# A change to a kernel

A Trainium2 kernel in raw Bass. Each change is traced through the code before it is run; then its result is given, and at the end why.

## The inputs

From the reference program:

~~~python
D_MODEL = 1024
BATCH = 1
SEQ = 128
DEPTH = 1
DEC_BATCH = 1
DEC_SEQ = 2048
PAST_LEN = 256
GRID_W = 64
MIX_POOL = D_MODEL // 2
POOL_WINDOWS = (2, 4, 8, 16)
N_POOL_GROUPS = len(POOL_WINDOWS)
POOL_GROUP_CH = MIX_POOL // N_POOL_GROUPS
SSD_INNER = D_MODEL - MIX_POOL
SSD_HEAD_DIM = 64
SSD_HEADS = SSD_INNER // SSD_HEAD_DIM
SSD_GROUPS = 2
SSD_STATE = 128
CONV_K = 5
CHUNK = 128
CONV_DIM = SSD_INNER + 2 * SSD_GROUPS * SSD_STATE
D_IN_PROJ = MIX_POOL + SSD_INNER + CONV_DIM + 2 * SSD_HEADS
N_EXPERTS = 16
EXPERT_FF = D_MODEL
CAPACITY_FACTOR = 2
N_MOD = 6
POS_BASE = 10000.0
EPS = 1e-6
kernel_name = 'hybrid_pool_ssd_ec_diffusion_step'
~~~

The reference program's inputs, by name, type and shape:

~~~text
x_prompt: float32 [1, 128, 1024]
x_sample: float32 [1, 2048, 1024]
state_ssm_fwd: float32 [1, 1, 8, 64, 128]
state_ssm_bwd: float32 [1, 1, 8, 64, 128]
c: float32 [1, 1024]
c_ctx: float32 [1024]
norm_mix_g: float32 [1, 1024]
w_ada: float32 [1, 1024, 6144]
b_ada: float32 [1, 6144]
w_in: float32 [1, 1024, 2064]
pool_w: float32 [1, 4, 128, 128]
pool_scale: float32 [1, 512]
conv_w: float32 [1, 5, 1024]
conv_b: float32 [1, 1024]
a_log_fwd: float32 [1, 8]
a_log_bwd: float32 [1, 8]
dt_bias_fwd: float32 [1, 8]
dt_bias_bwd: float32 [1, 8]
d_skip: float32 [1, 8]
ssm_norm_g: float32 [1, 512]
w_out: float32 [1, 1024, 1024]
norm_ffn_g: float32 [1, 1024]
w_router: float32 [1, 1024, 16]
w_gate: float32 [1, 16, 1024, 1024]
w_up: float32 [1, 16, 1024, 1024]
w_down: float32 [1, 16, 1024, 1024]
final_norm_g: float32 [1024]
~~~

## The kernel

This version passes the check below. Parts that the changes do not touch are left out, as marked.

~~~python
from contextlib import ExitStack
import numpy as np
import concourse.bass as bass
from concourse import mybir
F32 = mybir.dt.float32
F32R = mybir.dt.float32r
BF16 = mybir.dt.bfloat16
I32 = mybir.dt.int32
U32 = mybir.dt.uint32
ALU = mybir.AluOpType
ACT = mybir.ActivationFunctionType
AX_X = mybir.AxisListType.X
P = 128
D = 1024
KD = D // P
CTX, LAT = 128, 2048
T = CTX + LAT
NT = T // P
GRID_W = 64
MOD_T = 6 * KD
MIXC = 16
H, HD, NS = 8, 64, 128
HH = 2 * H
NE = 16
CAP_L, CAP_C = 2 * LAT // NE, 2 * CTX // NE
ROWS = CAP_L + CAP_C
# ... lines 27 to 32 left out
C_LAT, C_CTX, G_MIX, G_FFN, G_FIN, G_SSM, S_POOL, B_CONV, W_CONV = 0, 8, 16, 24, 32, 40, 44, 48, 56
NCOL = 96
R_DTB, R_ALOG, R_DSKIP, R_EDGE = 0, 16, 32, 40
NROW = 40 + 64
SH_A, SC_A, G_A, SH_M, SC_M, G_M = (n * KD for n in range(6))
# ... lines 38 to 67 left out
class Chain:
# ... lines 69 to 78 left out
    def link(self, ins):
        self.n += 1
        ins.then_inc(self.sem, 1)
        self.eng.wait_ge(self.sem, self.base + self.n)
# ... lines 83 to 88 left out
class Kit:
# ... lines 90 to 92 left out
    def sb(self, name, shape, dt=F32):
        return self.ctx.enter_context(self.nc.sbuf_tensor(f"{self.stage}_{name}", shape, dt))
    def ps(self, name, shape, dt=F32):
# ... lines 96 to 107 left out
    nc.all_engine_barrier()
    Kit.used.clear()
def tile_cols(i):
# ... lines 111 to 116 stand in the diff
CHUNKS = [(P * (CHUNK_LAST[m] + 1 - n), P * n) for m, n in enumerate(CHUNK_TILES)]
NM = len(CHUNKS)
def pieces(t0, n):
    if t0 < CTX:
        return [(0, CTX - t0, U_CTX + t0), (CTX - t0, n - (CTX - t0), U_LAT)]
    return [(0, n, U_LAT + t0 - CTX)]
# ... lines 123 to 140 left out
def early_group(m, q):
    return NM * 0 + 4 * m + q
def steady_group(j, m):
    return 4 * NM + NM * j + m
def bank_of(s):
    r = s - 4 * NM
    if 0 <= r < NM * Z_AT:
        return (5, 6, 7, 0)[r % 4]
    return 5 + s % 3 if r < 0 else (7, 6)[r % 2]
def bank_before(s):
    for r in range(s - 1, -1, -1):
        if bank_of(r) == bank_of(s):
# ... lines 153 to 159 stand in the diff
            turned += 1
        for q in range(4):
            events.append(("product", m, q))
            if q == 2:
                events.append(("dt_turn", m))
            if m + 1 < NM and turned < NT and turned <= CHUNK_LAST[m + 1] + 1:
# ... lines 166 to 171 stand in the diff
        bada, scond = k.sb("bada", [P, MOD_T]), k.sb("scond", [P, KD, STRIP])
        sel_dt = k.sb("sel_dt", [2 * HH, HH])
        stat = k.sb("stat", [P, 2, 4])
        sel = stat[:, :, 3]
# ... lines 176 to 189 left out
        dtraw = shared("dtraw", [P, KD, 2 * HH])
        dtw = k.sb("dtw", [P, KD, 2 * HH], F32R)
        u = k.sb("u", [P, 2, UW])
        zst = k.sb("zst", [P, 512])
        with ExitStack() as early:
            ke = Kit(nc, early, "early")
            xin, xn = ke.sb("xin", [P, 2, D]), ke.sb("xn", [P, 2, D])
# ... lines 197 to 203 stand in the diff
            hb, xb, tmp = kb.sb("hb", [P, NB_H, 512]), kb.sb("xb", [P, NB_X, 6, P]), kb.sb("tmp", [P, 512])
        acc = k.sb("acc", [P, 2, UW])
        g.kept_at = nc.sbuf_base
        g.dec, g.nacum, g.v_acum, g.wend = (k.sb(n, [P, NT, HH]) for n in ("dec", "nacum", "v_acum", "wend"))
        k.sb("gap", [P, 5632 - UW * 2 - 4 * NT * HH])
        hhi = k.sb("hhi", [P, KD, T], F32R)
        ht = shared("ht", [P, KD, T])
        hlo = k.sb("hlo", [P, KD, T], F32R)
        ps = k.ps("ps", [P, 8, 512])
        ps_t = [ps[:, 2 * b:2 * b + 2, :].rearrange("p a (k n) -> p (a k) n", n=P) for b in range(2)]
        ps_cols, ps_bada, ps_row = ps[:, 2, 0:NCOL], ps[:, 2, 128:128 + MOD_T], ps[:, 2, 256:256 + NROW]
        ps_dt = ps[:, 4, 0:NT * HH]
        ps_block, ps_mod = ps[:, 4, :], ps[:, 3, 0:8].rearrange("p (m w) -> p m w", w=2)
        ps_sums = [ps[:, 1, o:o + NT * H].rearrange("p (i h) -> p i h", h=H) for o in (0, 256)]
        ps_tot = ps[:, 2, 0:NT * HH].rearrange("p (i h) -> p i h", h=HH)
        ps_x, ps_b, ps_s = ps[:, 1:3, :], (ps[:, 0, 0:256], ps[:, 5, 0:256]), ps[:, 3:5, :]
        def sems(*names):
            return [k.sem(n) for n in names]
        vectors_loaded, consts_made, ones_made, turned, cols_copied, cond_ready, sel_made = sems(
            "vectors_loaded", "consts_made", "ones_made", "turned", "cols_copied", "cond_ready", "sel_made")
        wa_loaded = k.sems("wa_loaded", NB_FIRST)
        block_done, block_copied, mod_turned, mod_chain = sems("block_done", "block_copied", "mod_turned", "mod_chain")
# ... lines 226 to 228 left out
        pos_added, ssq_done, std_done, rstd_done, xn_done, xt_done = sems(
            "pos_added", "ssq_done", "std_done", "rstd_done", "xn_done", "xt_done")
        ht_act, ht_dve, hi_done, lo_done = sems("ht_act", "ht_dve", "hi_done", "lo_done")
        dtw_loaded, w_loaded = k.sem("dtw_loaded"), k.sems("w_loaded", 3)
        whi_done, wlo_done = k.sems("whi_done", 4), k.sems("wlo_done", 4)
        macro_done, u_done, dt_turned, dt_copied = sems("macro_done", "u_done", "dt_turned", "dt_copied")
        z_stored = k.dma_sem("z_stored")
# ... lines 236 to 250 left out
        w_in = io["w_in"][0].rearrange("(k p) n -> p k n", p=P)
        w_ada = io["w_ada"][0].rearrange("(k p) n -> p k n", p=P)
        mixed = io["mixed"]
        x_lat, x_ctx = io["x_sample"][0], io["x_prompt"][0]
        vecs = [
            (pack[C_LAT:C_LAT + 8, :], io["c"][0].rearrange("(r p) -> r p", p=P)),
            (pack[C_CTX:C_CTX + 8, :], io["c_ctx"].rearrange("(r p) -> r p", p=P)),
            (pack[G_MIX:G_MIX + 8, :], io["norm_mix_g"][0].rearrange("(r p) -> r p", p=P)),
# ... lines 259 to 266 left out
            (row[:, 16:24], io["a_log_fwd"]), (row[:, 24:32], io["a_log_bwd"]),
            (row[:, 32:40], io["d_skip"]), (row[:, 40:104], io["edge_inv"]),
# ... lines 269 to 274 stand in the diff
        def w_count(j):
            return 2 + j // 2
        @block.sync
        def _(sp):
            for dst_v, src in vecs:
                sp.dma_start(dst_v, src).then_inc(vectors_loaded, 16)
            def load_pos(i):
# ... lines 282 to 284 left out
                for n in range(2):
                    r = 2 * (i - 1) + n
                    src = io["pos_row"][r:r + 1, :].broadcast_to([GRID_W, 512])
# ... lines 288 to 300 left out
            def load_w(buf, col):
                sp.dma_start(wraw[buf][:, :, :], w_in[:, :, col:col + P]).then_inc(w_loaded[buf], 16)
            load_x(0)
            for n in range(2):
                sp.dma_start(pcol[GRID_W * n:GRID_W * n + GRID_W, :], io["pos_col"]).then_inc(pcol_loaded, 16)
            load_x(1)
# ... lines 307 to 314 stand in the diff
            for i in range(4, NT):
                load_x(i)
            half = 0
            def load_half():
# ... lines 319 to 323 left out
                else:
                    sp.wait_ge(macro_done, 4 * NM)
                n, part = NB_FIRST + half // 2, half % 2
                sp.dma_start(whalf[:, :, :], w_ada[:, 4 * part:4 * part + 4, 512 * n:512 * n + 512]).then_inc(half_loaded, 16)
                half += 1
            def load_column(j):
                if j < 2:
                    sp.wait_ge(macro_done, early_group(NM - 1, 1 + j) + 1)
# ... lines 332 to 356 left out
            for at in GAPS:
# ... lines 358 to 364 left out
                if j == NS_COL - 1:
                    t0, n1 = CHUNKS[m]
                    sp.wait_ge(u_done, steady_group(j, m) + 1)
                    for po, pn, uo in pieces(t0, n1):
                        sp.dma_start(mixed[slot_of("z", 3), :, t0 + po:t0 + po + pn], u[:, 0, uo:uo + pn]).then_inc(z3_stored, 16)
# ... lines 370 to 373 left out
        def _(pool):
            pool.memset(g.ident[:, :], 0.0).then_inc(ones_made, 1)
# ... lines 376 to 378 left out
            pool.memset(scond[:, :, :], 0.0).then_inc(ones_made, 1)
            pool.wait_ge(ones_made, 5)
            pool.affine_select(out=g.ident[:, :], in_=g.ident[:, :], compare_op=ALU.not_equal, fill=1.0,
                               base=0, pattern=[[-1, P]], channel_multiplier=1).then_inc(consts_made, 1)
            pool.affine_select(out=g.tri_le[:, :], in_=g.ones[:, :], compare_op=ALU.is_ge, fill=0.0,
                               base=0, pattern=[[1, P]], channel_multiplier=-1).then_inc(consts_made, 1)
            pool.affine_select(out=g.tri_ge[:, :], in_=g.ones[:, :], compare_op=ALU.is_ge, fill=0.0,
                               base=0, pattern=[[-1, P]], channel_multiplier=1).then_inc(consts_made, 1)
            for b in range(2):
                for lo, hi in ((0, U_CTX), (U_CTX + CTX, U_LAT), (U_END, UW)):
                    pool.memset(u[:, b, lo:hi], 0.0).then_inc(pads_zero, 1)
            def store_x(i):
                b = i % 2
                pool.wait_ge(x_loaded[b], 16 * (i // 2) + 16)
                pool.wait_ge(pos_loaded[b], 32 * ((i + 1) // 2))
                pool.tensor_tensor(xin[:, b, 0:512], xin[:, b, 0:512], prow[:, b, :], ALU.add).then_inc(row_added, 1)
# ... lines 395 to 416 stand in the diff
                slot = slot_of(kind, n)
                pool.dma_start(mixed[slot, :, 0:CTX], src[:, b, U_CTX:U_CTX + CTX]).then_inc(sem, 16)
                pool.dma_start(mixed[slot, :, CTX:T], src[:, b, U_LAT:U_END]).then_inc(sem, 16)
# ... lines 420 to 423 left out
            def load_piece(x):
                t0, n = CHUNKS[x]
                if x:
                    pool.wait_ge(late_stored, 16 * x)
                pool.dma_start(zst[:, 0:n], mixed[4, :, t0:t0 + n]).then_inc(z_back, 16)
            def store_piece(x):
                t0, n = CHUNKS[x]
                pool.wait_ge(z_silu, x + 1)
                pool.dma_start(mixed[4, :, t0:t0 + n], zst[:, 0:n]).then_inc(late_stored, 16)
            pool.wait_ge(row_turned, NB - NB_FIRST)
            pool.wait_ge(z_stored, 16 * (NM + 1))
            load_piece(0)
            store("z", 1, 0, u, u_stored[0], (u_done, steady_group(Z_AT, NM)))
# ... lines 437 to 442 left out
            store("z", 2, 1, u, u_stored[1], (u_done, steady_group(Z_AT + 1, NM)))
# ... lines 444 to 448 left out
                pool.wait_ge(acc_stored[b], 32 * 6)
            g.mixed_stored = [(z_stored, 16 * (NM + 1)), (u_stored[0], 32), (z3_stored, 16 * (NM + 1)), (u_stored[1], 32),
# ... lines 451 to 466 stand in the diff
                r = bank_before(s)
                if r is not None:
                    pe.wait_ge(u_done, r + 1)
                out = bank_of(s)
                if buf is None:
                    for kk in range(KD):
                        for q, h in enumerate((hhi, hlo)):
                            mm = pe.matmul(ps[0:2 * HH, out, 0:n], dtw[:, kk, :], h[:, kk, t0:t0 + n],
                                           start=(kk == 0 and q == 0), stop=(kk == KD - 1 and q == 1))
                else:
                    for kk in range(KD):
                        for q, (wt, h) in enumerate(((whi, hhi), (whi, hlo), (wlo, hhi))):
                            mm = pe.matmul(ps[:, out, 0:n], wt[buf][:, kk, :], h[:, kk, t0:t0 + n],
                                           start=(kk == 0 and q == 0), stop=(kk == KD - 1 and q == 2))
                mm.then_inc(macro_done, 1)
            def dt_turn(m):
                pe.wait_ge(sel_made, 2)
                pe.wait_ge(u_done, early_group(m, 0) + 1)
                for q in range(CHUNK_TILES[m]):
                    i = CHUNKS[m][0] // P + q
                    mm = pe.matmul(ps_dt[:, HH * i:HH * i + HH], zst[0:2 * HH, P * q:P * q + P], sel_dt[:, :],
                                   start=True, stop=True)
                mm.then_inc(dt_turned, 1)
            def mod_half(h):
# ... lines 491 to 495 left out
                for kk in range(4):
                    mm = pe.matmul(ps_block[STRIP * kk:STRIP * kk + STRIP, :], scond[:, 4 * (h % 2) + kk, :], whalf[:, kk, :],
# ... lines 498 to 506 stand in the diff
                if n:
                    pe.wait_ge(mod_added, n)
                for m in range(4):
                    tr = pe.matmul(ps_mod[:, m, :], zst[:, P * m:P * m + P], sel, start=True, stop=True)
                tr.then_inc(row_turned, 1)
            pe.wait_ge(vectors_loaded, 16 * len(vecs))
            pe.wait_ge(consts_made, 1)
            pe.transpose(ps_cols, pack[:, :], g.ident[0:NCOL, 0:NCOL]).then_inc(turned, 1)
            pe.transpose(ps_bada, packb[:, :], g.ident[0:MOD_T, 0:MOD_T]).then_inc(turned, 1)
            pe.matmul(ps_row, ones_row[:, :], row[:, :], start=True, stop=True).then_inc(turned, 1)
            def block_product(n):
# ... lines 518 to 537 stand in the diff
                elif what == "dt_turn":
                    dt_turn(at[0])
# ... lines 540 to 550 stand in the diff
                pe.matmul(ps_sums[0], g.tri_le[:, :], g.dec[:, :, 0:H], start=True, stop=True)
                pe.matmul(ps_sums[1], g.tri_ge[:, :], g.dec[:, :, H:HH], start=True, stop=True)
                pe.matmul(ps_tot, g.ones[:, :], g.dec[:, :, :], start=True, stop=True).then_inc(sums_done, 1)
            def turn_state():
                pe.wait_ge(st_loaded, 16)
                pe.wait_ge(row_copied, NB - NB_FIRST)
                for a in range(4):
                    ins = pe.transpose(ps_s[:, 1, P * a:P * a + P], st[:, a, :], g.ident[:, :])
                ins.then_inc(st_turned, 1)
            def turn_back(n):
# ... lines 561 to 564 left out
                else:
                    pe.wait_ge(u_done, steady_group(Z_AT, 0))
# ... lines 567 to 572 left out
            def back_state(n):
# ... lines 574 to 576 left out
                if n < 2:
                    pe.wait_ge(st_copied, 1)
                    pe.wait_ge(mod_added, NB - NB_FIRST)
                else:
                    pe.wait_ge(bh_done, n - 1)
                for a in range(2):
                    mm = pe.matmul(ps_s[:, b, 256 * a:256 * a + 256], bt[:, b, P * a:P * a + P],
                                   xw[:, b, 256 * a:256 * a + 256], start=True, stop=True)
                mm.then_inc(bs_done, 1)
            h = 0
            for j, (kind, n) in enumerate(STEADY):
                pe.wait_ge(wlo_done[w_buffer(j)], w_count(j))
                for m in range(NM):
# ... lines 590 to 599 left out
                        mod_half(h)
                        h += 1
                    if m == 2 and j >= 2 and j - 2 < NB - NB_FIRST:
# ... lines 603 to 610 stand in the diff
            act.activation(g.rows[:, :], ps_row, ACT.Copy).then_inc(cols_copied, 1)
            act.wait_ge(cols_copied, 3)
            act.wait_ge(ones_made, 5)
            act.activation(scond[:, :, 0], g.cols[:, C_CTX:C_CTX + 8], ACT.Silu).then_inc(cond_ready, 1)
            act.activation(scond[:, :, 1], g.cols[:, C_LAT:C_LAT + 8], ACT.Silu).then_inc(cond_ready, 1)
            def spread(i):
                b = i % 2
                act.wait_ge(x_loaded[b], 16 * (i // 2) + 16)
                if i:
# ... lines 620 to 643 stand in the diff
                act.activation(whi[buf][:, :, :], wraw[buf][:, :, :], ACT.Copy).then_inc(whi_done[buf], 1)
            def copy_out(s, m, dst_u, func=ACT.Copy):
                act.wait_ge(macro_done, s + 1)
                for po, pn, uo in pieces(*CHUNKS[m]):
                    ins = act.activation(dst_u[:, uo:uo + pn], ps[:, bank_of(s), po:po + pn], func)
                ins.then_inc(u_done, 1)
            def early_out(m, q):
                s, n = early_group(m, q), CHUNKS[m][1]
                if q == 0:
                    if m:
                        act.wait_ge(z_stored, 16 * (m + 1))
                    act.wait_ge(macro_done, s + 1)
                    act.activation(zst[0:2 * HH, 0:n], ps[0:2 * HH, bank_of(s), 0:n], ACT.Copy).then_inc(u_done, 1)
                elif q == 3:
# ... lines 658 to 681 stand in the diff
                    i = at[0]
                    for group in waiting:
# ... lines 684 to 695 stand in the diff
                        split_w(2, 1)
                elif what == "product":
                    waiting.append(at)
            for group in waiting:
                if group == [NM - 1, 3]:
                    split_w(0, 2)
                early_out(*group)
            act.wait_ge(dt_turned, NM)
# ... lines 704 to 707 left out
            def row_out(n):
# ... lines 709 to 711 left out
                else:
                    act.wait_ge(z_stored, 16 * (NM + 1))
                act.activation(zst[:, :], ps_block, ACT.Copy).then_inc(row_copied, 1)
            def rate_exp():
                act.activation(g.rows[:, R_ALOG:R_ALOG + HH], g.rows[:, R_ALOG:R_ALOG + HH], ACT.Exp).then_inc(rate_act, 1)
                act.wait_ge(rate_chain, V_MAG)
                act.activation(g.dec[:, :, :], g.dec[:, :, :], ACT.Exp, scale=-1.0).then_inc(rate_act, 1)
# ... lines 719 to 735 left out
            def z_piece(x):
                n = CHUNKS[x][1]
                act.wait_ge(z_back, 16 * x + 16)
                act.activation(zst[:, 0:n], zst[:, 0:n], ACT.Silu).then_inc(z_silu, 1)
# ... lines 740 to 775 left out
        def _(dve):
            dve.wait_ge(consts_made, 1)
            dve.tensor_reduce(sel, g.ident[:, :].rearrange("p (s w) -> p w s", w=STRIP)[:, 0:2, :], AX_X, ALU.add
                              ).then_inc(sel_made, 1)
            dve.tensor_tensor(sel_dt[:, :], g.ident[0:2 * HH, 0:HH], g.ident[0:2 * HH, HH:2 * HH], ALU.add).then_inc(sel_made, 1)
# ... lines 781 to 787 left out
            def scale(i):
                b = i % 2
                dve.wait_ge(std_done, i + 1)
# ... lines 791 to 807 stand in the diff
                dve.wait_ge(whi_done[buf], nth)
                dve.tensor_tensor(wlo[buf][:, :, :], wraw[buf][:, :, :], whi[buf][:, :, :].bitcast(F32),
                                  ALU.subtract).then_inc(wlo_done[buf], 1)
            place(0)
# ... lines 812 to 840 stand in the diff
            split_w(1, 1)
            scale(4)
            for i in range(5, NT + 2):
                modulate(i - 2)
                if i < NT:
                    place(i)
                low(i - 2)
                if i == 5:
                    split_w(2, 1)
                if i < NT:
                    scale(i)
            chain = Chain(dve, conv_chain)
            def conv(t):
                b = t % 2
# ... lines 855 to 861 stand in the diff
                    dve.wait_ge(acc_stored[b], 32 * (t // 2))
                out = acc[:, b, U_CTX:U_END]
                chain.link(dve.tensor_scalar(out, u[:, b, U_CTX - 2:U_END - 2], g.cols[:, W_CONV + t:W_CONV + t + 1],
                                             g.cols[:, B_CONV + t:B_CONV + t + 1], ALU.mult, ALU.add))
                for q in range(1, 5):
                    at = W_CONV + 8 * q + t
                    ins = dve.scalar_tensor_tensor(out, u[:, b, U_CTX + q - 2:U_END + q - 2], g.cols[:, at:at + 1], out,
# ... lines 869 to 873 left out
            def pooling(x):
# ... lines 875 to 880 left out
                dve.wait_ge(u_done, steady_group(POOL_AT + x, NM))
# ... lines 882 to 906 left out
            def add_mod(n):
                dve.wait_ge(row_turned, n + 1)
                at = 4 * (NB_FIRST + n)
                dve.tensor_tensor(g.mod[:, at:at + 4, :], ps_mod[:, :, :],
                                  bada[:, at:at + 4].unsqueeze(2).broadcast_to([P, 4, 2]), ALU.add).then_inc(mod_added, 1)
# ... lines 912 to 918 left out
            def rate_start():
                dve.wait_ge(dt_copied, 1)
                bias = g.rows[:, R_DTB:R_DTB + HH].unsqueeze(1).broadcast_to([P, NT, HH])
# ... lines 922 to 953 left out
            def carry(n):
# ... lines 955 to 959 left out
                dec = g.dec[:, 16 - n, H:HH]
# ... lines 961 to 965 left out
                dve.tensor_tensor(hb[:, to, :], tmp[:, :], ps_s[:, n % 2, :], ALU.add).then_inc(bh_done, 1)
            def scale_router():
# ... lines 968 to 974 stand in the diff
            conv(0)
            split_w(1, 2)
            conv(1)
            rate_start()
            for j, (kind, n) in enumerate(STEADY):
                if 1 <= j < NS_COL - 1 and j != LATE_W[0]:
                    split_w(w_buffer(j + 1), w_count(j + 1))
                if 0 <= j - 2 < NB - NB_FIRST:
# ... lines 983 to 1009 left out
def load_z(sp, g, io, i):
    b, cols = i % 2, slice(P * i, P * i + P)
    sp.dma_start(g.mz[:, b, :, :], io["mixed"][4:16, :, cols].rearrange("s p t -> p s t")).then_inc(g.mz_loaded[b], 16)
def load_rest(sp, g, io, i):
    b, cols = i % 2, slice(P * i, P * i + P)
    sp.dma_start(g.mp[:, b, :, :], io["mixed"][0:4, :, cols].rearrange("s p t -> p s t")).then_inc(g.mp_loaded[b], 16)
    sp.dma_start(g.xs[:, b, :], io["resid"][cols, :]).then_inc(g.xs_loaded[b], 16)
def prelude(nc, g, io):
    with ExitStack() as ctx:
# ... lines 1019 to 1043 left out
        def _(pool):
# ... lines 1045 to 1051 left out
            pool.tensor_copy(g.identb[:, :], g.ident[:, :]).then_inc(masks_made, 1)
# ... lines 1053 to 1062 left out
            pool.tensor_copy(g.acum_t[BARS:P, :].rearrange("p (n t) -> p n t", t=P),
                             bars[BARS:P, 0:1, :].broadcast_to([P - BARS, NT, P])).then_inc(masks_made, 1)
# ... lines 1065 to 1068 left out
        def _(pe):
            def row_part(x):
                w, half = x // 2, x % 2
                for kk in range(4):
                    at = G_A + 4 * half + kk
                    mm = pe.matmul(ps_row[:, x, P * kk:P * kk + P], g.mod[:, at:at + 1, w].broadcast_to([P, P]),
                                   g.ident[:, :], start=True, stop=True)
                mm.then_inc(row_done, 1)
            def turn_sums(q):
# ... lines 1078 to 1082 left out
                for i in range(4 * q, min(4 * q + 4, NT)):
                    mm = pe.matmul(ps_a[0:N3, q % 2, P * (i % 4):P * (i % 4) + P], stack[:, i, :], g.identb[:, :],
                                   start=True, stop=True)
                mm.then_inc(sums_turned, 1)
# ... lines 1087 to 1121 left out
        def _(dve):
            for n in range(5):
                v = g.v_acum
                at = stack[:, :, HH * (n // 2):HH * (n // 2) + HH]
# ... lines 1126 to 1145 left out
def mixer(nc, g, io):
    with ExitStack() as ctx:
# ... lines 1148 to 1163 left out
        xr, xn = k.sb("xr", [P, 2, D]), g.xn
# ... lines 1165 to 1174 left out
        S = {}
# ... lines 1176 to 1186 left out
        mixed = io["mixed"]
# ... lines 1188 to 1213 left out
        def store_n(queue, i):
            queue.wait_ge(S["xn_done"], i + 1)
            queue.dma_start(io["normed"][cols(i), :], xn[:, i % 2, :]).then_inc(xn_stored[i % 2] if i < LAST else last_stored, 16)
        @block.sync
        def _(sp):
# ... lines 1219 to 1225 left out
            for i in range(2, NT):
                b = i % 2
                sp.wait_ge(S["ymm_done"], i - 1)
                sp.dma_start(mz[:, b, :, :], mixed[4:16, :, cols(i)].rearrange("s p t -> p s t")).then_inc(mz_loaded[b], 16)
                sp.dma_start(hb[:, b, :], io["back"][16 - i, :, :]).then_inc(hb_loaded[b], 16)
                sp.wait_ge(S["mlo_done"], i - 1)
                sp.dma_start(mp[:, b, :, :], mixed[0:4, :, cols(i)].rearrange("s p t -> p s t")).then_inc(mp_loaded[b], 16)
# ... lines 1233 to 1238 left out
        def _(pool):
            def skip(i):
                pool.wait_ge(S["xt_done"], i + 1)
# ... lines 1242 to 1277 left out
        def _(pe):
# ... lines 1279 to 1293 left out
            def turn(i):
                b = i % 2
                pe.wait_ge(mz_loaded[b], 16 * (i // 2) + 16)
                if i:
                    pe.wait_ge(S["comb_done"], i)
                for a in range(4):
                    ins = pe.transpose(b0[:, P * a:P * a + P], mz[:, b, X + a, :], g.ident[:, :])
                ins.then_inc(S["x_turned"], 1)
                if i >= 2:
                    pe.wait_ge(S["hf_done"], i - 1)
                for a in range(2):
                    pe.matmul(b2[:, 256 + P * a:256 + P * a + P], mz[:, b, B + a, :], mz[:, b, C + a, :],
                              start=True, stop=True)
                for a in range(2):
                    ins = pe.transpose(b2[:, P * a:P * a + P], mz[:, b, B + a, :], g.ident[:, :])
                ins.then_inc(S["cb_done"], 1)
                if i == 0:
                    fold(0)
                    fold(1)
                    pe.wait_ge(S["exp_done"], 4)
                for a in range(4):
                    ins = pe.transpose(b1[:, P * a:P * a + P], mz[:, b, Z + a, :], g.ident[:, :])
                ins.then_inc(S["turned"], 1)
            def scan(i):
                b = i % 2
                pe.wait_ge(S["m_done"], i + 1)
                pe.wait_ge(S["xt_done"], i + 1)
# ... lines 1321 to 1353 left out
            def turn_states():
                pe.wait_ge(S["so_copied"], 2)
                for d in range(2):
                    for a in range(4):
                        at = 512 * (1 - d) + P * a
# ... lines 1359 to 1399 left out
            def fold(f):
                if f == 0:
                    pe.wait_ge(g.wo_loaded[0], 32)
                elif f == 2:
                    pe.wait_ge(S["xt_done"], 1)
# ... lines 1405 to 1426 left out
            def turn_rows(i, part):
# ... lines 1428 to 1437 left out
                for kk in range(4):
                    at = P * (4 * part + kk)
                    ins = pe.transpose(row_bank(i, part)[:, P * kk:P * kk + P], xr[:, i % 2, at:at + P], g.ident[:, :])
                ins.then_inc(S[("xa_turned", "xb_turned")[part]], 1)
# ... lines 1442 to 1519 left out
        def _(act):
            def copies(i):
# ... lines 1522 to 1527 left out
                act.activation(xt[:, :], b0[:, :], ACT.Copy).then_inc(S["xt_done"], 1)
# ... lines 1529 to 1531 left out
                act.wait_ge(S["turned"], i + 1)
                act.activation(zt[:, i % 2, :], b1[:, :], ACT.Copy).then_inc(S["zt_done"], 1)
            def decay_exps(i, quads):
                if i:
                    act.wait_ge(S["diag_done"], i)
                for q in quads:
# ... lines 1538 to 1540 left out
                    for hh in range(4):
                        c = 4 * q + hh
                        ins = act.activation(ex[:, q, P * hh:P * hh + P], quad_bank(i, q)[:, P * hh:P * hh + P], ACT.Exp,
                                             bias=g.nacum[:, i, c:c + 1])
                    ins.then_inc(S["exp_done"], 1)
            roots = [0]
            def root(i, s, n, ssq, r0):
                act.wait_ge(S[ssq], i + 1)
                act.activation(s[:, 1:2], s[:, 0:1], ACT.Ln, bias=g.eps[:, 0:1], scale=1.0 / n).then_inc(S["act_chain"], 1)
# ... lines 1550 to 1713 left out
            def low(i):
                hi, lo = parts_of(i)
                dve.wait_ge(S["mhi_done"], i + 1)
                dve.tensor_tensor(lo[:, 0:4, :], mp[:, i % 2, :, :], hi[:, 0:4, :].bitcast(F32), ALU.subtract)
                dve.tensor_tensor(lo[:, 4:8, :], my[:, :, :], hi[:, 4:8, :].bitcast(F32), ALU.subtract
                                  ).then_inc(S["mlo_done"], 1)
# ... lines 1720 to 1816 left out
NV = 5
BITS = 30
STEP = 2
# ... lines 1820 to 1826 left out
def keep_running(pe, g, room, n):
    for _ in range(n):
        pe.transpose(room, g.ident[:, :], g.ident[:, :])
# ... lines 1830 to 1833 left out
        thr, after = k.sb("thr", [P, 1], I32), k.sb("after", [P, 1], I32)
# ... lines 1835 to 1839 left out
        off, base = k.sb("off", [P, 2]), k.sb("base", [P, 2])
# ... lines 1841 to 1855 left out
        gt, eq, sel = (k.sb(n, [P, NT, NE], BF16) for n in ("gt", "eq", "sel"))
# ... lines 1857 to 2167 left out
NCH = 12
RAW, RING = 3, 4
# ... lines 2170 to 2194 left out
        hhi, hlo = k.sb("hhi", [P, KD, ROWS], F32R), k.sb("hlo", [P, KD, ROWS], F32R)
# ... lines 2196 to 2871 left out
        g.ident, g.ones = k.sb("ident", [P, P]), k.sb("ones", [P, P])
        g.tri_le, g.tri_ge = k.sb("tri_le", [P, P]), k.sb("tri_ge", [P, P])
        g.cols, g.rows = k.sb("cols", [P, NCOL]), k.sb("rows", [P, NROW])
        g.mod = k.sb("mod", [P, MOD_T, 2])
        g.scale_a, g.scale_m = k.sb("scale_a", [P, KD, 2]), k.sb("scale_m", [P, KD, 2])
# ... lines 2877 to 2902 left out
            g.xn = kk.sb("xn", [P, 2, D])
# ... lines 2904 to 2950 left out
~~~

## The check

Each version is built for the chip and then run in the instruction-level simulator with its race detector on. The run must end, and the outputs must be finite and agree with the reference within bounds. A version can fail by a data race, a semaphore race, a deadlock, NaN or inf, wrong values, a read of memory that it has not written, or a refusal by the build. The simulator fills memory that was never written with NaN and refuses most reads of bytes that still belong to an earlier tile.

## Change 1, to the kernel above

~~~diff
--- before.py
+++ after.py
@@ -111,6 +111,10 @@
     return bass.ds(i * P, P)
 NB, NB_FIRST = 12, 4
 NB_X, NB_H = 3, 3
+BLOCKS = (0, 2, 1, 3)
+BLOCK_SLOT = (0, 2, 1, 3)
+ROW_SLOT = (1, 0, 2, 3)
+NSTART = 3
 STRIP = 32
 CHUNK_TILES = (3, 3, 3, 4, 4)
 CHUNK_LAST = tuple(sum(CHUNK_TILES[:m + 1]) - 1 for m in range(5))
@@ -153,7 +157,7 @@
             return r
     return None
 def early_order():
-    events, turned = [], 2
+    events, turned = [], NSTART
     for m in range(NM):
         while turned < NT and turned <= CHUNK_LAST[m] + (1 if m else 0):
             events.append(("turn", turned))
@@ -166,6 +170,14 @@
                 events.append(("turn", turned))
                 turned += 1
     return events
+def half_event(part, i):
+    return NSTART * part + i + 1
+def tile_event(i):
+    return half_event(1, i) if i < NSTART else i + NSTART + 1
+def turned_event(i):
+    return i + 1 if i < 2 else i + 2
+def slot_in(i, kk):
+    return (kk, 4 + kk - 2)[kk // 2] if i < NSTART and kk < 4 else (2 + kk - 4, kk)[kk // 6] if i < NSTART else kk
 def front(nc, g, io):
     with ExitStack() as ctx:
         k = Kit(nc, ctx, "front")
@@ -197,7 +209,7 @@
             prow, pcol = ke.sb("prow", [P, 2, 512]), ke.sb("pcol", [P, 512])
             pack, packb = ke.sb("pack", [NCOL, P]), ke.sb("packb", [MOD_T, P])
             row, ones_row = ke.sb("row", [1, NROW]), ke.sb("ones_row", [1, P])
-            wa = ke.sb("wa", [P, NB_FIRST, KD, 512])
+            wa_slots = ke.sb("wa", [P, NB_FIRST, KD, 512])
             mod_row = ke.sb("mod_row", [P, NB_FIRST, 512])
         with ExitStack() as short:
             kb = Kit(nc, short, "back")
@@ -269,6 +281,8 @@
         ]
         order = early_order()
         NHALF = 2 * (NB - NB_FIRST)
+        def wa(n):
+            return wa_slots[:, BLOCK_SLOT[n], :, :]
         block = ctx.enter_context(nc.Block())
         def w_buffer(j):
             return j % 2
@@ -307,8 +321,8 @@
             sp.wait_ge(wa_loaded[2], 16)
             load_x(2)
             sp.wait_ge(wa_loaded[3], 16)
+            sp.dma_start(dtraw[:, :, HH:2 * HH], w_in[:, :, 2048:2048 + HH]).then_inc(dtw_loaded, 16)
             load_x(3)
-            sp.dma_start(dtraw[:, :, HH:2 * HH], w_in[:, :, 2048:2048 + HH]).then_inc(dtw_loaded, 16)
             load_w(0, column_of("conv", 0))
             load_w(1, column_of("conv", 1))
             load_w(2, column_of("z", 0))
@@ -395,22 +409,10 @@
                 pool.wait_ge(row_added, i)
                 pool.wait_ge(pos_added, i)
                 pool.dma_start(io["resid"][P * i:P * i + P, :], xin[:, i % 2, :]).then_inc(xs_stored[i % 2], 16)
-            def store_z(m):
-                pool.wait_ge(u_done, early_group(m, 3) + 1)
-                t0, n = CHUNKS[m]
-                at = 0
-                for n1 in ((CTX, n - CTX) if m == 0 else (n,)):
-                    pool.dma_start(mixed[4, :, t0 + at:t0 + at + n1], zst[:, at:at + n1]).then_inc(z_stored, 16)
-                    at += n1
-            stored_z = 0
             for i in range(1, NT):
                 store_x(i)
                 if i == 2:
                     pool.dma_start(io["resid"][0:P, :], x_ctx).then_inc(xs_stored[0], 16)
-                if stored_z + 1 < NM and i == min(CHUNK_LAST[stored_z + 1] + 3, NT - 1):
-                    store_z(stored_z)
-                    stored_z += 1
-            store_z(NM - 1)
             def store(kind, n, b, src, sem, ready):
                 s, v = ready
                 pool.wait_ge(s, v)
@@ -451,16 +453,19 @@
                               (late_stored, 16 * NM)]
         @block.tensor
         def _(pe):
-            def turn(i):
+            def turn(i, part=None):
                 b = i % 2
                 pe.wait_ge(xn_done, i + 1)
                 if i == 1:
                     pe.wait_ge(cols_copied, 3)
-                if i >= 2:
-                    pe.wait_ge(ht_act, i - 1)
-                    pe.wait_ge(ht_dve, i - 1)
-                for kk in range(KD):
-                    ins = pe.transpose(ps_t[b][:, kk, :], xn[:, b, P * kk:P * kk + P], g.ident[:, :])
+                if i == 2:
+                    pe.wait_ge(ht_act, half_event(part, 0))
+                    pe.wait_ge(ht_dve, half_event(part, 0))
+                if i > 2:
+                    pe.wait_ge(ht_act, tile_event(i - 2))
+                    pe.wait_ge(ht_dve, tile_event(i - 2))
+                for kk in range(KD) if part is None else range(4 * part, 4 * part + 4):
+                    ins = pe.transpose(ps_t[b][:, slot_in(i, kk), :], xn[:, b, P * kk:P * kk + P], g.ident[:, :])
                 ins.then_inc(xt_done, 1)
             def group(s, m, buf):
                 t0, n = CHUNKS[m]
@@ -498,9 +503,9 @@
                                    start=(h % 2 == 0), stop=(h % 2 == 1))
                 mm.then_inc(half_done, 1)
             def turn_block(n):
-                pe.wait_ge(block_copied, n + 1)
+                pe.wait_ge(block_copied, BLOCKS.index(n) + 1)
                 for m in range(4):
-                    tr = pe.matmul(ps[:, 4 + n, 2 * m:2 * m + 2], mod_row[:, n, P * m:P * m + P], sel, start=True, stop=True)
+                    tr = pe.matmul(ps[:, 4 + n, 2 * m:2 * m + 2], mod_row[:, ROW_SLOT[n], P * m:P * m + P], sel, start=True, stop=True)
                 tr.then_inc(mod_turned, 1)
             def turn_row(n):
                 pe.wait_ge(row_copied, n + 1)
@@ -518,20 +523,26 @@
                 pe.wait_ge(wa_loaded[n], 16)
                 for kk in range(KD):
                     strip = slice(STRIP * (kk % 4), STRIP * (kk % 4) + STRIP)
-                    mm = pe.matmul(ps[strip, 4 + n, :], scond[:, kk, :], wa[:, n, kk, :], start=(kk < 4), stop=(kk >= 4))
+                    mm = pe.matmul(ps[strip, 4 + n, :], scond[:, kk, :], wa(n)[:, kk, :], start=(kk < 4), stop=(kk >= 4))
                 mm.then_inc(block_done, 1)
             pe.wait_ge(cond_ready, 2)
             pe.wait_ge(sel_made, 1)
             block_product(0)
             turn(0)
+            block_product(2)
+            turn_block(0)
+            turn_block(2)
             block_product(1)
-            turn_block(0)
-            block_product(2)
+            turn(1)
+            keep_running(pe, g, ps[:, 7, 0:P], 24)
+            block_product(3)
+            turn(2, 0)
             turn_block(1)
-            block_product(3)
-            turn_block(2)
             turn_block(3)
-            turn(1)
+            pe.wait_ge(mod_chain, 2)
+            keep_running(pe, g, ps[:, 4, 0:P], 8)
+            turn(2, 1)
+            keep_running(pe, g, ps[:, 4, 0:P], 16)
             for what, *at in order:
                 if what == "turn":
                     turn(at[0])
@@ -540,11 +551,11 @@
                 else:
                     m, q = at
                     if q == 0:
-                        pe.wait_ge(lo_done, CHUNK_LAST[m] + 1)
+                        pe.wait_ge(lo_done, tile_event(CHUNK_LAST[m]))
                     if m == 0:
                         pe.wait_ge(wlo_done[q - 1 if q else 3], 1)
                         if q == 0:
-                            pe.wait_ge(mod_chain, 2)
+                            pe.wait_ge(mod_chain, 6)
                     group(early_group(m, q), m, q - 1 if q else None)
             def sums():
                 pe.wait_ge(rate_chain, V_RATE)
@@ -603,8 +614,8 @@
                         turn_row(j - 2)
         @block.scalar
         def _(act):
-            for n in range(NB_FIRST):
-                act.dma_start(wa[:, n, :, :], w_ada[:, :, 512 * n:512 * n + 512]).then_inc(wa_loaded[n], 16)
+            for n in BLOCKS:
+                act.dma_start(wa(n), w_ada[:, :, 512 * n:512 * n + 512]).then_inc(wa_loaded[n], 16)
             act.wait_ge(turned, 3)
             act.activation(g.cols[:, :], ps_cols, ACT.Copy).then_inc(cols_copied, 1)
             act.activation(bada[:, :], ps_bada, ACT.Copy).then_inc(cols_copied, 1)
@@ -620,24 +631,35 @@
                     act.wait_ge(pos_added, i)
                     act.wait_ge(row_added, i)
                 if i >= 2:
-                    act.wait_ge(xt_done, i - 1)
+                    act.wait_ge(xt_done, turned_event(i - 2))
                     act.wait_ge(rstd_done, i - 1)
                 act.activation(xn[:, b, :], xin[:, b, :], ACT.Square, accum_out=stat[:, b, 0:1]).then_inc(ssq_done, 1)
                 act.wait_ge(ssq_done, i + 1)
                 act.activation(stat[:, b, 1:2], stat[:, b, 0:1], ACT.Sqrt, bias=g.eps[:, 0:1], scale=1.0 / D
                                ).then_inc(std_done, 1)
+            def split_part(part, i):
+                b, v = i % 2, 0 if i == 0 else 1
+                cols, parts = slice(P * i, P * i + P), slice(4 * part, 4 * part + 4)
+                act.wait_ge(xt_done, i + 1 if i < 2 else 3 + part)
+                if i == 0:
+                    act.wait_ge(mod_chain, 4 * part + 4)
+                for kk in range(4 * part, 4 * part + 2):
+                    ins = act.activation(ht[:, kk, cols], ps_t[b][:, slot_in(i, kk), :], ACT.Identity,
+                                         scale=g.scale_a[:, kk, v:v + 1], bias=g.mod[:, SH_A + kk, v:v + 1])
+                ins.then_inc(ht_act, 1)
+                act.wait_ge(ht_act, half_event(part, i))
+                act.wait_ge(ht_dve, half_event(part, i))
+                act.activation(hhi[:, parts, cols], ht[:, parts, cols], ACT.Copy).then_inc(hi_done, 1)
             def split_x(i):
                 b, v = i % 2, 0 if i == 0 else 1
                 cols = slice(P * i, P * i + P)
-                act.wait_ge(xt_done, i + 1)
-                if i == 0:
-                    act.wait_ge(mod_chain, 3)
+                act.wait_ge(xt_done, turned_event(i))
                 for kk in range(4):
                     ins = act.activation(ht[:, kk, cols], ps_t[b][:, kk, :], ACT.Identity,
                                          scale=g.scale_a[:, kk, v:v + 1], bias=g.mod[:, SH_A + kk, v:v + 1])
                 ins.then_inc(ht_act, 1)
-                act.wait_ge(ht_act, i + 1)
-                act.wait_ge(ht_dve, i + 1)
+                act.wait_ge(ht_act, tile_event(i))
+                act.wait_ge(ht_dve, tile_event(i))
                 act.activation(hhi[:, :, cols], ht[:, :, cols], ACT.Copy).then_inc(hi_done, 1)
             def split_w(buf, nth):
                 act.wait_ge(w_loaded[buf], 16 * nth)
@@ -658,24 +680,37 @@
                     act.wait_ge(dt_turned, m + 1)
                     act.wait_ge(macro_done, s + 1)
                     act.activation(zst[:, 0:n], ps[:, bank_of(s), 0:n], ACT.Copy).then_inc(u_done, 1)
+                    act.wait_ge(u_done, s + 1)
+                    t0, at = CHUNKS[m][0], 0
+                    for n1 in ((CTX, n - CTX) if m == 0 else (n,)):
+                        act.dma_start(mixed[4, :, t0 + at:t0 + at + n1], zst[:, at:at + n1]).then_inc(z_stored, 16)
+                        at += n1
                 else:
                     if m == 0:
                         act.wait_ge(pads_zero, 6)
                     copy_out(s, m, u[:, q - 1, :])
             def block_out(n):
-                act.wait_ge(block_done, n + 1)
-                act.activation(mod_row[:, n, :], ps[:, 4 + n, :], ACT.Copy).then_inc(block_copied, 1)
+                act.wait_ge(block_done, BLOCKS.index(n) + 1)
+                act.activation(mod_row[:, ROW_SLOT[n], :], ps[:, 4 + n, :], ACT.Copy).then_inc(block_copied, 1)
             spread(0)
             block_out(0)
+            block_out(2)
+            spread(1)
             block_out(1)
-            spread(1)
-            block_out(2)
+            split_part(0, 0)
+            split_part(0, 1)
+            spread(2)
             block_out(3)
-            split_x(0)
-            spread(2)
-            split_x(1)
+            split_part(0, 2)
+            split_part(1, 0)
+            split_part(1, 1)
             act.wait_ge(dtw_loaded, 16)
             act.activation(dtw[:, :, 0:HH], dtraw[:, :, HH:2 * HH], ACT.Copy).then_inc(whi_done[3], 1)
+            split_part(1, 2)
+            spread(3)
+            split_w(0, 1)
+            split_w(1, 1)
+            spread(4)
             waiting = []
             for what, *at in order:
                 if what == "turn":
@@ -684,12 +719,6 @@
                         early_out(*group)
                     waiting = []
                     split_x(i)
-                    if i == 2:
-                        spread(3)
-                        split_w(0, 1)
-                        split_w(1, 1)
-                        spread(4)
-                        continue
                     if i + 2 < NT:
                         spread(i + 2)
                     if i == 3:
@@ -791,17 +820,44 @@
                 dve.reciprocal(stat[:, b, 2:3], stat[:, b, 1:2]).then_inc(rstd_done, 1)
                 dve.wait_ge(rstd_done, i + 1)
                 dve.tensor_scalar(xn[:, b, :], xin[:, b, :], stat[:, b, 2:3], None, ALU.mult).then_inc(xn_done, 1)
+            def modulate_part(part, i):
+                b, v = i % 2, 0 if i == 0 else 1
+                cols = slice(P * i, P * i + P)
+                dve.wait_ge(xt_done, i + 1 if i < 2 else 3 + part)
+                for kk in range(4 * part + 2, 4 * part + 4):
+                    ins = dve.tensor_scalar(ht[:, kk, cols], ps_t[b][:, slot_in(i, kk), :], g.scale_a[:, kk, v:v + 1],
+                                            g.mod[:, SH_A + kk, v:v + 1], ALU.mult, ALU.add)
+                ins.then_inc(ht_dve, 1)
+            def low_part(part, i):
+                cols, parts = slice(P * i, P * i + P), slice(4 * part, 4 * part + 4)
+                dve.wait_ge(hi_done, half_event(part, i))
+                dve.tensor_tensor(hlo[:, parts, cols], ht[:, parts, cols], hhi[:, parts, cols].bitcast(F32), ALU.subtract
+                                  ).then_inc(lo_done, 1)
+            def add_blocks(part):
+                base = 4 * part
+                dve.wait_ge(mod_turned, 2 * part + 2)
+                for n in (part, 2 + part):
+                    dve.tensor_tensor(g.mod[:, 4 * n:4 * n + 4, :], ps[:, 4 + n, 0:8].rearrange("p (m w) -> p m w", w=2),
+                                      bada[:, 4 * n:4 * n + 4].unsqueeze(2).broadcast_to([P, 4, 2]), ALU.add).then_inc(mod_chain, 1)
+                dve.wait_ge(mod_chain, base + 2)
+                kks = slice(4 * part, 4 * part + 4)
+                gains = g.cols[:, G_MIX + 4 * part:G_MIX + 4 * part + 4].unsqueeze(2).broadcast_to([P, 4, 2])
+                dve.tensor_tensor(g.scale_a[:, kks, :], g.mod[:, SC_A + 4 * part:SC_A + 4 * part + 4, :], gains, ALU.mult
+                                  ).then_inc(mod_chain, 1)
+                dve.wait_ge(mod_chain, base + 3)
+                dve.tensor_tensor(g.scale_a[:, kks, :], g.scale_a[:, kks, :], gains, ALU.add).then_inc(mod_chain, 1)
+                dve.wait_ge(mod_chain, base + 4)
             def modulate(i):
                 b, v = i % 2, 0 if i == 0 else 1
                 cols = slice(P * i, P * i + P)
-                dve.wait_ge(xt_done, i + 1)
+                dve.wait_ge(xt_done, turned_event(i))
                 for kk in range(4, KD):
                     ins = dve.tensor_scalar(ht[:, kk, cols], ps_t[b][:, kk, :], g.scale_a[:, kk, v:v + 1],
                                             g.mod[:, SH_A + kk, v:v + 1], ALU.mult, ALU.add)
                 ins.then_inc(ht_dve, 1)
             def low(i):
                 cols = slice(P * i, P * i + P)
-                dve.wait_ge(hi_done, i + 1)
+                dve.wait_ge(hi_done, tile_event(i))
                 dve.tensor_tensor(hlo[:, :, cols], ht[:, :, cols], hhi[:, :, cols].bitcast(F32), ALU.subtract
                                   ).then_inc(lo_done, 1)
             def split_w(buf, nth):
@@ -812,29 +868,26 @@
             scale(0)
             place(1)
             scale(1)
+            add_blocks(0)
+            modulate_part(0, 0)
+            modulate_part(0, 1)
+            low_part(0, 0)
+            low_part(0, 1)
             place(2)
-            dve.wait_ge(mod_turned, NB_FIRST)
-            dve.tensor_tensor(g.mod[:, 0:4 * NB_FIRST, :].rearrange("p (n m) w -> p n m w", n=NB_FIRST),
-                              ps[:, 4:8, 0:8].rearrange("p n (m w) -> p n m w", w=2),
-                              bada[:, 0:4 * NB_FIRST].rearrange("p (n m) -> p n m", n=NB_FIRST).unsqueeze(3)
-                              .broadcast_to([P, NB_FIRST, 4, 2]), ALU.add).then_inc(mod_chain, 1)
-            dve.wait_ge(mod_chain, 1)
-            gains = g.cols[:, G_MIX:G_MIX + 8].unsqueeze(2).broadcast_to([P, KD, 2])
-            dve.tensor_tensor(g.scale_a[:, :, :], g.mod[:, SC_A:SC_A + 8, :], gains, ALU.mult).then_inc(mod_chain, 1)
-            dve.wait_ge(mod_chain, 2)
-            dve.tensor_tensor(g.scale_a[:, :, :], g.scale_a[:, :, :], gains, ALU.add).then_inc(mod_chain, 1)
-            dve.wait_ge(mod_chain, 3)
-            modulate(0)
-            modulate(1)
-            low(0)
             scale(2)
-            low(1)
-            modulate(2)
+            modulate_part(0, 2)
+            low_part(0, 2)
+            add_blocks(1)
+            modulate_part(1, 0)
+            modulate_part(1, 1)
+            low_part(1, 0)
+            low_part(1, 1)
+            modulate_part(1, 2)
             dve.wait_ge(whi_done[3], 1)
             dve.tensor_tensor(dtw[:, :, HH:2 * HH], dtraw[:, :, HH:2 * HH], dtw[:, :, 0:HH].bitcast(F32),
                               ALU.subtract).then_inc(wlo_done[3], 1)
+            low_part(1, 2)
             place(3)
-            low(2)
             scale(3)
             split_w(0, 1)
             place(4)
@@ -855,7 +908,7 @@
                 chain.start(t)
                 dve.wait_ge(u_done, early_group(NM - 1, 1 + t) + 1 if t < 2 else steady_group(t - 2, NM))
                 if t == 0:
-                    dve.wait_ge(xt_done, NT)
+                    dve.wait_ge(xt_done, turned_event(NT - 1))
                     for n in range(2):
                         dve.wait_ge(xs_stored[n], 16 * ((NT + 1 - n) // 2))
                 if t >= 2:
@@ -968,7 +1021,7 @@
                 dve.wait_ge(mod_added, NB - NB_FIRST)
                 gains = g.cols[:, G_FFN:G_FFN + 8].unsqueeze(2).broadcast_to([P, KD, 2])
                 dve.tensor_tensor(g.scale_m[:, :, :], g.mod[:, SC_M:SC_M + 8, :], gains, ALU.mult).then_inc(mod_chain, 1)
-                dve.wait_ge(mod_chain, 4)
+                dve.wait_ge(mod_chain, 9)
                 dve.tensor_tensor(g.scale_m[:, :, :], g.scale_m[:, :, :], gains, ALU.add)
             pool_links = [0]
             split_w(0, 2)
~~~

### Trace

1. The hunks in order.
 - Constants BLOCKS, BLOCK_SLOT, ROW_SLOT, NSTART.
 - `early_order` starts at tile 3; event-count helpers and `slot_in` are new.
 - `wa` becomes `wa_slots` behind a function.
 - The `dtraw` load moves before `load_x(3)`.
 - `store_z` leaves the gpsimd queue.
 - PE: `turn` gains halves; `turn_block` and `block_product` are reindexed; `keep_running` goes to banks 7 and 4; tile 2 is turned early.
 - ACT: block loads are reordered; `split_part`, the z store and a new start order appear.
 - DVE: `modulate_part`, `low_part`, `add_blocks`.
 - Wait values change in `conv` (xt_done) and `scale_router` (mod_chain 9).

2. `slot_in` for i<3 maps kk 0..7 to 0,1,4,5,2,3,6,7. `ps_t[b]` slots 0-3 are bank 2b and 4-7 are bank 2b+1. ACT reads kk 0,1 and 4,5, hence bank 2b; DVE reads kk 2,3 and 6,7, hence bank 2b+1. The Trainium skill says any two engines on one bank and quadrant at once raise a collision; ACT and DVE stay apart in both halves.

3. Counts. PE increments xt_done: tile 0→1, tile 1→2, halves of tile 2→3 and 4, tile 3→5, tile 16→18. `turned_event` gives 1, 2, 4, 5, 18. ht_act, ht_dve, hi_done and lo_done all follow (0,0),(0,1),(0,2),(1,0),(1,1),(1,2) = 1..6, then tile 3 = 7. `half_event(1,0)` = 4, `tile_event(1)` = 5, `tile_event(2)` = 6, `tile_event(3)` = 7. All agree.

4. Does `turn(2, 0)` write banks 0 and 1 while someone reads tile 0 there? It waits for ht_act and ht_dve 1, so half 0 of tile 0 is read. Half 1 on ACT waits `mod_chain, 4 * part + 4` = 8, and on DVE follows `add_blocks(1)`, which waits mod_turned 4. That count comes from `turn_block(3)`, behind `turn(2, 0)` on PE, where matmuls complete in program order. `turn(2, 1)` waits for 4 on both, past (0,2) and (1,0). `turn(3)` waits for 5, so banks 2 and 3 are drained. Ordered.

5. Block banks. BLOCKS.index gives blocks 0,2,1,3 the counts 1..4, matching PE product order and ACT `block_out` order. `turn_block` order 0,2,1,3 gives mod_turned 2 for add_blocks(0) and 4 for add_blocks(1). Blocks 0 and 2 hold shift and scale columns 0-3 and 8-11, which half 0 needs; blocks 1 and 3 hold 4-7 and 12-15. mod_chain reaches 4, then 8, then 9 in `scale_router`.

6. `keep_running(..., ps[:, 7, 0:P], 24)` stands before `block_product(3)`, the first other printed user of bank 7, which starts with start=True. The calls into bank 4 follow `pe.wait_ge(mod_chain, 2)`: DVE has read bank 4 for block 0, and ACT's copy preceded `turn_block(0)`. Their results are unread; dt products there use start=True. Product (0,0) goes to bank 5 and waits mod_chain 6, the point where banks 5 and 7 have been read.

7. SBUF aliasing is the sharper question: the early buffers are released before `acc`, `hhi` and `hlo` are allocated. In words: xin 0, xn 2048, prow 4096, pcol 5120, pack 5632, packb 5760, row 5888, ones_row 5992, wa 6120 to 22504, mod_row 22504 to 24552. acc plus the four small tensors plus `gap` total 5632, so `hhi` starts at 5632, 2176 words per kk, and ends at 23040. The body of `shared` is left out; `ht` is taken here to begin at 23040, the hardest case for mod_row.

8. Does half 0 overwrite weights still needed? `hhi` kk 0..3 for tiles 0-2 covers 5632-6016, 7808-8192, 9984-10368, 12160-12544: pack rows already turned, then wa slots 0 (6120-10216) and 1 (10216-14312). BLOCK_SLOT puts blocks 0 and 2 there, and both products precede mod_turned 2. Blocks 1 and 3, perhaps still loading, lie from 14312 up. Half 1 (kk 4..7, 14336-21248) hits slots 2 and 3, after mod_chain 8. The permutation exists for this and covers it.

9. `ht` kk=0 tiles 0-2 covers 23040-23424, inside mod_row slot 1 (23016-23528). ROW_SLOT[0]=1 keeps block 0 there, already turned; `block_out(1)` and `block_out(3)` write slots 2 and 3 later, from 23528 on. Tile 3 reaches slot 2, block 1, after its turn. No overlap survives.

10. Deadlock walk.
 - ACT `spread(2)` needs `place(2)`; DVE reaches it after low_part(0,1), which needs hi_done 2, issued earlier on ACT.
 - `split_part(0, 2)` needs PE `turn(2, 0)`, which needs `scale(2)`, which needs `spread(2)`: earlier.
 - `block_out(3)` needs only product 3, ahead of `turn(2, 0)`.
 - DVE dtw waits whi_done[3], issued before `split_part(1, 2)`; dtw_loaded no longer waits behind `load_x(3)`.
 - `spread(4)` needs `place(4)`, which needs DVE `split_w(0, 1)`, whose ACT half precedes `spread(4)`.
 - In the loop, turn 3 brings `split_x(3)`, `spread(5)`, `split_w(2, 1)`; product (0,3) comes after turn 5 and finds it. No cycle.

11. `spread(4)` overwrites xn[0] after xt_done 4, both halves of tile 2; `spread(2)` waits for 1, `spread(3)` for 2.

12. z store on ACT: `early_out(m, 3)` waits `u_done, s + 1`, so the copy has completed before `act.dma_start`. Two transfers at m=0 raise z_stored to 32, what m=1 waits for; the total is 16*(NM+1) = 96, unchanged. gpsimd loses `store_z`'s u_done waits, but the x stores carry their own, and `load_piece` still follows `z_stored, 16 * (NM + 1)`. SBUF to DRAM without a cast is legal from ACT.

13. `early_order` from 3: product 0, turn 3, product 1, turn 4, product 2, dt_turn, turn 5, product 3, turn 6. Chunk 0 ends at tile 2, already turned; chunk 1 waits lo_done `tile_event(5)` = 9. `conv` waits 18, equal to the total.

14. The riskiest new access is the half-0 `hhi` write over the weight area while blocks 1 and 3 are in use; the BLOCK_SLOT permutation and `act.wait_ge(mod_chain, 4 * part + 4)` close it. Residual risk lies in unseen lines that count these semaphores. The forecast is a pass.

Verdict before the run: it passes the check (chance of passing: 87 in 100).

### Result

The version passed the check. It also gave the right result on a Trainium2 chip.

## Why change 1 passed

A near version failed with a data race:

~~~text
RaceCondition: Single-core race (core 0)
WRITE(shared_ht) without proper synchronization with prior op READ(early_mod_row) which is PE instruction #94, but this WRITE is only synchronized with PE instructions through #87.
Prior Instruction I-596 :  PE Matmult out=[dt.float32@front_ps_set+3588:[[4096, 128], [1, 2]]] in=[dt.float32@front_stat_set+3:[[8, 128], [4, 2]], dt.float32@early_mod_row_set+768:[[2048, 128], [1, 128]]] start_tensor_calc=True stop_tensor_calc=True tile_size=(128, 128) tile_position=(0, 0) 
[cut]
~~~

From that version to this one:

~~~diff
--- before.py
+++ after.py
@@ -114,5 +114,5 @@
 BLOCKS = (0, 2, 1, 3)
 BLOCK_SLOT = (0, 2, 1, 3)
-ROW_SLOT = (2, 0, 3, 1)
+ROW_SLOT = (1, 0, 2, 3)
 NSTART = 3
 STRIP = 32
~~~

The tightest place is where the release of the early buffers lets `ht` reuse `mod_row`. With the trace's base of 23040 (the body of `shared` is left out), `ht` kk 0 of tiles 0-2 occupies words 23040-23424, inside `mod_row` slot 1 (23016-23528). `ROW_SLOT = (1, 0, 2, 3)` puts block 0 there. The first write, `split_part(0, 0)`, passes `act.wait_ge(mod_chain, 4 * part + 4)`, and `add_blocks(0)` reaches 4 only after mod_turned 2, so after `turn_block(0)`.

The near version's `(2, 0, 3, 1)` puts block 3 in slot 1. The message reads `early_mod_row` +768, which is slot 1, m=2, and writes +3588, which is bank 7: `turn_block(3)`. The write is likely `split_part(0, 2)`. It waits only for xt_done 3, the end of `turn(2, 0)`; four matmuls of `turn_block(1)` and two of block 3 then lie before m=2, which fits #87 and #94. Tile 2 at 23296-23424 overlaps the m=2 words 23272-23400.

The deciding rule, from the message, is that a write over reused bytes must be synchronized with the last read of them. The code shows which semaphore does so.

The trace in hindsight. Step 9 decided it, with step 7's layout: slot 1 must belong to a block turned before mod_turned 2, and block 0 is one. Step 9 is wrong about block 1: "`block_out(1)` and `block_out(3)` write slots 2 and 3 later" and "Tile 3 reaches slot 2, block 1". `ROW_SLOT[1]` is 0, so block 1 uses 22504-23016, below `ht`, and slot 2 holds block 2, turned before mod_turned 2. The closure still stands. Step 7 took the base of `ht` from the unprinted `shared`; the near run's overlap agrees with that base. The pass settles step 14's doubt about unseen counts for the simulator, and the chip gave the right result too.

To carry over. When a change starts writing a reused buffer earlier while some of its old blocks are still live, map each old slot through its permutation and check that the block on the first-written bytes is one whose last read the writer's wait already covers.
